# A change to a kernel

A Trainium2 kernel in Tile. Each change is traced through the code before it is run; then its result is given, and at the end why.

## The inputs

From the reference program:

~~~python
D_MODEL = 1024
BATCH = 1
SEQ = 256
DEPTH = 2
CHUNK = 64
N_A = DEPTH // 2
N_B = DEPTH - N_A
N_DENSE = (DEPTH + 1) // 2
N_MOE = DEPTH // 2
GMLP_CHUNK = 128
A_FFN = 6 * D_MODEL
A_HALF = A_FFN // 2
A_GROUPS = 8
A_GROUP_DIM = A_HALF // A_GROUPS
B_HEAD_DIM = 64
B_HEADS = D_MODEL // B_HEAD_DIM
Q_BLOCK = 128
D_FF = ((8 * D_MODEL // 3 + 255) // 256) * 256
N_EXPERTS = 8
TOP_K = 2
D_EXPERT = 7 * D_MODEL // 2
RMS_EPS = 1e-6
NEG_INF = -1e30
DEPTH_2 = 1
MIX_WIDTH = D_MODEL
ATT_HEADS = 8
ATT_HEAD_DIM = 64
ATT_W = ATT_HEADS * ATT_HEAD_DIM
ROPE_DIM = ATT_HEAD_DIM // 4
ROPE_THETA = 500000.0
MOBA_BLOCK = 256
MOBA_TOPK = 3
Q_BLOCK_2 = 64
MLSTM_HEADS = 4
MLSTM_QK_DIM = 64
MLSTM_V_DIM = 128
ML_QK_W = MLSTM_HEADS * MLSTM_QK_DIM
ML_V_W = MLSTM_HEADS * MLSTM_V_DIM
MLSTM_CHUNK = 64
D_FF_2 = 4 * D_MODEL
EPS = 1e-6
IN_SPLITS = (ATT_W, ATT_W, ATT_W, ML_QK_W, ML_QK_W, ML_V_W, ML_V_W, MLSTM_HEADS, MLSTM_HEADS)
_drawn_inputs = setup_inputs
def setup_inputs(seed=0):
    out = dict(first_inputs(seed))
    for name, value in second_inputs(seed + 1).items():
        if name != "x":
            out[name + "_2"] = value
    return out
def setup_inputs(seed=0):
    import zlib
    import numpy as np
    out = dict(_drawn_inputs(seed))
    spreads = {}
    factors = {'kv_norm_g': 8.0,
     'kv_b_f': 2.775,
     'k_norm_g': 2.831,
     'b_norm_g': 3.402,
     'q_norm_g': 8.0,
     'b_igate_2': 64.0,
     'g_mlstm_out_2': 66.917,
     'g_mix_post_2': 54.525,
     'g_mlp_pre_2': 55.826,
     'g_mlp_post_2': 84.64,
     'm_norm_g': 4.067}
    for name, (base, spread) in spreads.items():
        noise = np.random.default_rng([zlib.crc32(name.encode()), seed]).standard_normal(out[name].shape)
        drawn = base * np.exp(spread * noise) if base else spread * noise
        out[name] = __import__('jax').numpy.asarray(drawn.astype(out[name].dtype))
    for name, factor in factors.items():
        out[name] = (out[name] * factor).astype(out[name].dtype)
    return out
~~~

## The kernel

This version passes the check below. Parts that the changes do not touch are left out, as marked.

~~~python
import math
from contextlib import ExitStack
from fractions import Fraction
import numpy as np
import concourse.bass as bass
import concourse.tile as tile
from concourse import mybir
from concourse._compat import with_exitstack
F32 = mybir.dt.float32
F32R = mybir.dt.float32r
I32 = mybir.dt.int32
AF = mybir.ActivationFunctionType
OP = mybir.AluOpType
AX = mybir.AxisListType
D = 1024
KD = D // 128
NT = 2
# ... lines 18 to 23 left out
CAP = 96
# ... lines 25 to 32 left out
):
    nc = tc.nc
    ACT, DVE, PE, POOL = nc.scalar, nc.vector, nc.tensor, nc.gpsimd
    const = ctx.enter_context(tc.tile_pool(name="const", bufs=1))
    small = ctx.enter_context(tc.tile_pool(name="small", bufs=4))
    comm = ctx.enter_context(tc.tile_pool(name="comm", bufs=2))
    wp = ctx.enter_context(tc.tile_pool(name="wp", bufs=3))
# ... lines 40 to 42 left out
    def pi():
        return ps_i.tile([128, 512], F32, name="pi")
    def pt():
        return ps_t.tile([128, 512], F32, name="pt")
    def po():
        return ps_o.tile([128, 512], F32, name="po")
# ... lines 49 to 51 left out
    h = [const.tile([128, D], F32, name=f"h{t}") for t in range(NT)]
    def load_h(t):
        nc.sync.dma_start(h[t], x[0, t * 128:(t + 1) * 128, :])
    g_a = comm.tile([128, D], F32, name="gb")
# ... lines 56 to 61 left out
    first = small.tile([128, 1], F32, name="first", bufs=1)
    ACT.activation(first, ident[:, 0:1], AF.Square)
    POOL.affine_select(ident, ident, pattern=[[1, 128]], compare_op=OP.is_equal, fill=0.0,
                       base=0, channel_multiplier=-1)
    tri = const.tile([128, 128], F32, name="tri")
    POOL.memset(tri, 1.0)
    POOL.affine_select(tri, tri, pattern=[[1, 128]], compare_op=OP.is_ge, fill=0.0,
                       base=0, channel_multiplier=-1)
# ... lines 70 to 73 left out
    POOL.affine_select(maskb, maskb, pattern=[[-1, 128]], compare_op=OP.is_ge,
                       fill=NEG, base=0, channel_multiplier=1)
# ... lines 76 to 85 left out
    def rsqrt(ss, n, inv_d, out=None):
        v = small.tile([128, 32], F32, name="rs_v", bufs=2)[:, :n]
        w = small.tile([128, 32], F32, name="rs_w", bufs=2)[:, :n]
        i = small.tile([128, 32], I32, name="rs_i", bufs=2)[:, :n]
        t = small.tile([128, 32], F32, name="rs_t", bufs=2)[:, :n]
        y = small.tile([128, 32], F32, name="rs_y")[:, :n] if out is None else out
# ... lines 92 to 94 left out
        DVE.tensor_scalar(i, v.bitcast(I32), 1, None, op0=OP.logical_shift_right)
# ... lines 96 to 105 left out
        DVE.scalar_tensor_tensor(y, t, 2.38924456, y, op0=OP.add, op1=OP.mult)
        vyy(v)
        DVE.scalar_tensor_tensor(t, t, -10.0 / 3.0, t, op0=OP.add, op1=OP.mult)
        DVE.scalar_tensor_tensor(y, t, 5.0, y, op0=OP.add, op1=OP.mult)
        return y
    def log_sigmoid(dst, src, shape):
        def tmp(nm):
            return small.tile([128, 32], F32, name=nm, bufs=1)[:, :shape]
        a, e, s, s2, p = tmp("ls_a"), tmp("ls_e"), tmp("ls_s"), tmp("ls_s2"), tmp("ls_p")
        DVE.scalar_tensor_tensor(a, src, -1.0, src, op0=OP.mult, op1=OP.max)
        ACT.activation(e, a, AF.Exp, scale=-1.0)
        DVE.tensor_scalar(s, e, 2.0, None, op0=OP.add)
# ... lines 118 to 125 left out
        DVE.tensor_scalar(a, src, 0.0, None, op0=OP.min)
        DVE.tensor_sub(dst, a, p)
    class Unit:
        def __init__(self, K, N, pieces, kk=None, lazy=False, pool=None, spare=None):
            self.K, self.N, self.pieces, self.pool = K, N, pieces, pool
            self.raws, self.parts, self.done, self.k, self.at, self.ring = [], [], 0, 0, 0, []
            self.kk = 1024 // N if pool is not None or spare is not None else kk or 2048 // N
            while self.k < K and spare != []:
                self.load(spare.pop(0) if spare else None)
            if not lazy:
                self.split()
        def load(self, spare=None):
            N, k0 = self.N, self.k
            k1 = self.k = min(self.K, k0 + self.kk)
            if self.pool is not None:
                raw = comm.tile([128, 1024], F32, name="xn")
            elif spare is not None:
                sp, tag, bufs = spare
                raw = sp.tile([128, 1024], F32, name=tag, bufs=bufs)
            else:
                raw = wp.tile([128, 2048], F32, name="raw", bufs=raw_bufs)
            view = raw[:, :(k1 - k0) * N].rearrange("p (k n) -> p k n", n=N)
            for n0, n1, src in self.pieces:
                queue = nc.sync if self.pool is None else POOL
                queue.dma_start(view[:, :, n0:n1],
                                src[128 * k0:128 * k1, :].rearrange("(k p) n -> p k n", p=128))
            self.raws.append((raw, (k1 - k0) * N))
            self.ring.append(self.pool is None and spare is None)
        def split(self, one=1.0, after=0, sub=DVE):
# ... lines 155 to 160 left out
            for raw, w in self.raws[self.done:]:
                view = raw[:, :w].rearrange("p (k n) -> p k n", n=self.N)
                nk = w // self.N
                for k0 in range(0, nk, ks):
                    k1 = min(nk, k0 + ks)
                    if self.pool is not None:
                        hi = self.pool.tile([128, 1024], F32R, name="yhi", bufs=1)
# ... lines 168 to 171 left out
                    m = (k1 - k0) * self.N
                    hi, lo = (a[:, :m].rearrange("p (k n) -> p k n", n=self.N) for a in (hi, lo))
                    split(hi, lo, view[:, k0:k1], sub, one if len(self.parts) >= after else 1.0)
                    self.parts += [(hi[:, k], lo[:, k]) for k in range(k1 - k0)]
# ... lines 176 to 198 left out
    def proj(ps, xT, unit, K=KD):
        hi, lo = xT
        for k in range(K):
            PE.matmul(ps, hi[:, k, :], unit.hi(k), start=(k == 0), stop=False)
            PE.matmul(ps, hi[:, k, :], unit.lo(k), start=False, stop=False)
            PE.matmul(ps, lo[:, k, :], unit.hi(k), start=False, stop=(k == K - 1))
    def outproj(o, zT, unit, K, first, last, u0=0, mid=None):
        hi, lo = zT
        for ns in ((0,), (1,)) if last else ((0, 1),):
            if ns == (1,) and mid is not None:
                mid()
            for k in range(K):
                st, sp = first and k == 0, last and k == K - 1
                for n in ns:
                    c = slice(n * 512, n * 512 + 512)
                    PE.matmul(o[n], hi[:, k, :], unit.hi(u0 + k)[:, c], start=st, stop=False)
# ... lines 215 to 218 left out
    def transpose_split(hi, lo, src, K):
        for k0 in range(0, K, 4):
            kn = min(4, K - k0)
            p = pt().rearrange("p (k n) -> p k n", k=4)
            for k in range(kn):
                PE.transpose(p[:, k, :], src[:, (k0 + k) * 128:(k0 + k + 1) * 128], ident)
            split(hi[:, k0:k0 + kn, :], lo[:, k0:k0 + kn, :], p[:, :kn, :])
    def transpose_steps(hi, lo, src, K, bank):
        p, n = [], src.shape[0]
        def step(k):
            if k == 0:
                p.append(bank().rearrange("p (k n) -> p k n", k=4))
# ... lines 231 to 234 left out
    def run(steps):
        for f in steps:
            f()
    def gain(src_row, eng=None):
        g = comm.tile([128, D], F32, name="gb")
        bcast_row(g, src_row, eng)
        return g
    def ones_after(x):
        one = small.tile([128, 1], F32, name="one_after", bufs=2)
        DVE.tensor_scalar(one, x, 0.0, 1.0, op0=OP.mult, op1=OP.add)
        return one
    rstd = [None, None]
    def scaled(t, g, o=None, f=None):
        hg = comm.tile([128, D], F32, name="xn")
# ... lines 249 to 256 left out
    def scaled_T(hg):
        hi = comm.tile([128, KD, 128], F32R, name="xThi")
        lo = comm.tile([128, KD, 128], F32R, name="xTlo")
        transpose_split(hi, lo, hg, KD)
        return hi, lo
    def row_rstd(t, scr=None, both=False):
        if t == 0:
            rstd[0] = small.tile([128, NT], F32, name="rstd", bufs=3)
            rstd[1] = small.tile([128, NT], F32, name="rsum", bufs=2)
        scr = comm.tile([128, D], F32, name="xn") if scr is None else scr
        ts = slice(t, t + 1)
        ACT.activation(scr, h[t], AF.Square, accum_out=rstd[1][:, ts])
        if both:
            ts = slice(0, NT)
        if not both or t == NT - 1:
            rsqrt(rstd[1][:, ts], ts.stop - ts.start, 1.0 / D, rstd[0][:, ts])
    def rs(t):
        return rstd[0][:, t:t + 1]
    def prep(t, g, o=None, f=None, both=False):
        xT = scaled_T(scaled(t, g, o, f))
        row_rstd(t, both=both)
# ... lines 278 to 281 left out
    with tc.tile_pool(name="pa", bufs=2) as pa:
        load_h(1)
        units = [Unit(KD, 512, [(0, 512, a_w_in[0][:, A_HALF:A_HALF + 512])], kk=2, lazy=True)]
        xT = [prep(t, g_a, both=True) for t in range(NT)]
# ... lines 286 to 298 left out
        ssv = small.tile([128, 8, 8], F32, name="rk_gt", bufs=1)[:, 0:NT, 0:6]
        for c in range(6):
            un = units[0] if c == 0 else Unit(
                KD, 512, [(0, 512, a_w_in[0][:, A_HALF + 512 * c:A_HALF + 512 * c + 512])], kk=2 if c == 1 else None)
            for t in range(NT):
                p = pi()
# ... lines 305 to 310 left out
            if c == 1:
                g_f = gain(f_norm_g[0])
                p = pt()
# ... lines 314 to 317 left out
        ssum = small.tile([128, NT], F32, name="ssum")
        DVE.reduce_sum(ssum, ssv, axis=AX.X)
        rv = rsqrt(ssum, NT, 1.0 / A_HALF)
        o = [[po(), po()] for _ in range(NT)]
        prev = None
        def a_unit(g):
            return Unit(3, D, [(0, D, a_w_out[0][384 * g:384 * g + 384, :])])
        for g in range(8):
            c = slice(384 * g, 384 * g + 384)
            un = Unit(KD, 384, [(0, 384, a_w_in[0][:, c])], kk=4)
# ... lines 328 to 330 left out
            for t in range(NT):
                p = pi()
# ... lines 333 to 336 left out
            for t in range(NT):
# ... lines 338 to 341 left out
                p = pt()[:, :384]
# ... lines 343 to 365 left out
    def rotary(pool):
# ... lines 367 to 386 left out
        for _ in range(6):
            sc = Fraction(2) ** (11 - math.floor(math.log2(float(left))))
            part = Fraction(math.floor(left * sc)) / sc
            chunks.append(float(part))
            left -= part
        for part in reversed(chunks):
            for a in (alo, ahi.bitcast(F32)):
                DVE.tensor_scalar(pr, a, part, None, op0=OP.mult)
# ... lines 395 to 398 left out
        ACT.activation(sin[:, :, 0, :], acc, AF.Sin, scale=2.0 * math.pi)
        DVE.scalar_tensor_tensor(acc, acc, -1.0, acc, op0=OP.mult, op1=OP.max)
        DVE.tensor_scalar(acc, acc, -1.0, 0.25, op0=OP.mult, op1=OP.add)
        ACT.activation(cos[:, :, 0, :], acc, AF.Sin, scale=2.0 * math.pi)
    with tc.tile_pool(name="pf", bufs=2) as pf:
        g_b = gain(b_norm_g[0])
        o = [[po(), po()] for _ in range(NT)]
        prev = None
        NJ = D_FF // 256
        def f_unit(j):
            return Unit(2, D, [(0, D, f_w_out[0][256 * j:256 * j + 256, :])])
        for j in range(NJ):
            un = Unit(KD, 512, [(0, 256, f_w_in[0][:, 256 * j:256 * j + 256]),
                                (256, 512, f_w_in[0][:, D_FF + 256 * j:D_FF + 256 * j + 256])])
            zs = []
            for t in range(NT):
                p = pi()
# ... lines 416 to 440 left out
    def av_T(dst, p, ncol):
        q = pt()
# ... lines 443 to 457 left out
    def key_rows(pool, name, w, both):
        wa, wb = w[:, 0], w[:, 1]
        p = pt()[:, :256]
        PE.matmul(p, wa[:, 0, :], tri_ones, start=True, stop=False)
        if both:
# ... lines 463 to 469 left out
    def add_row(dst, r, rows, first):
        PE.matmul(dst, pair[:, r:r + 1].to_broadcast([128, 128]), rows, start=first, stop=True)
    def attention(pool, half, qT, kT, vv, o_dst, cum=None, lg_bufs=6):
        sums = [pool.tile([128, 8], F32, name="rs", bufs=4) for _ in range(NT)]
        ps, lgs, pTs, acc = {}, {}, {}, {}
# ... lines 475 to 478 left out
        def products(b, i):
            keys = 128 * (b + 1)
            for s in range(2):
                ps[b, i + s] = po()
            hs = [range(8)[heads(b, i + s)] for s in range(2)]
            for j in range(512 // keys):
                for s in range(2):
                    hh = hs[s][j]
                    pr = slice(64 * s, 64 * s + 64)
                    PE.matmul(ps[b, i + s][:, j * keys:(j + 1) * keys], qT[pr, hh // 2, 128 * b:128 * b + 128],
                              kT[pr, hh // 2, 0:keys], start=True, stop=cum is None)
                for s in range(2):
                    if cum is not None:
                        add_row(ps[b, i + s][:, j * keys:(j + 1) * keys], 8 * half + hs[s][j],
                                cum[0][:, 0:keys], False)
        def scores(b, i):
# ... lines 495 to 498 left out
            p = ps[b, i]
# ... lines 500 to 502 left out
            mx = small.tile([128, 4], F32, name="mx")[:, :nh]
            nm = small.tile([128, 4], F32, name="nm")[:, :nh]
            DVE.reduce_max(mx, p.rearrange("p (j k) -> p j k", j=nh), axis=AX.X)
# ... lines 506 to 518 left out
        def values(b, i):
            pT = pTs[b, i]
            if b not in acc:
                acc[b] = pi()
# ... lines 523 to 532 left out
    def head_T(dst, src, t, scale):
        n = src.shape[-1] // 128
        p = pt().rearrange("p (k n) -> p k n", k=4)[:, :n, :]
# ... lines 536 to 565 left out
    wr = const.tile([128, KD, 8], F32, name="wr")
    POOL.dma_start(wr, m_w_router[0].rearrange("(k p) e -> p k e", p=128))
    before = const.tile([128, 8, 8], F32, name="before")
    POOL.memset(before, 1.0)
    POOL.affine_select(before, before, pattern=[[1, 8], [-1, 8]], compare_op=OP.is_ge, fill=0.0,
                       base=-1, channel_multiplier=0)
    L = const.tile([128, NT, 8], F32, name="L")
    sel = const.tile([128, NT, 8], F32R, name="sel")
    sel1 = const.tile([128, NT, 8], F32, name="sel1")
    mgs = []
    def route(t, xf):
        for k0 in range(0, KD, 4):
            p = pt().rearrange("p (k n) -> p k n", k=4)
            for k in range(4):
                PE.transpose(p[:, k, :], mgs[t][:, (k0 + k) * 128:(k0 + k + 1) * 128], ident)
            if k0 == 0:
                ACT.activation(xf[:, k0:k0 + 4, :], p, AF.Copy)
            else:
                DVE.tensor_copy(xf[:, k0:k0 + 4, :], p)
        p = pt()[:, :8]
        for k in range(KD):
            PE.matmul(p, xf[:, k, :], wr[:, k, :], start=(k == 0), stop=(k == KD - 1))
        Lt = L[:, t, :]
        DVE.tensor_copy(Lt, p)
        gt, eq = (small.tile([128, 8, 8], F32, name=nm, bufs=1) for nm in ("rk_gt", "rk_eq"))
        rank = small.tile([128, 8], F32, name="rank", bufs=1)
        other, own = Lt[:, None, :].to_broadcast([128, 8, 8]), Lt[:, :, None].to_broadcast([128, 8, 8])
        DVE.tensor_tensor(eq, other, own, op=OP.is_equal)
        DVE.tensor_tensor(gt, other, own, op=OP.is_gt)
        DVE.tensor_mul(eq, eq, before)
        DVE.tensor_add(gt, gt, eq)
        DVE.reduce_sum(rank, gt, axis=AX.X)
        DVE.tensor_scalar(sel[:, t, :], rank, 1.5, None, op0=OP.is_le)
        DVE.tensor_scalar(sel1[:, t, :], rank, 0.5, None, op0=OP.is_le)
        return ones_after(rank[:, 0:1])
    ahead_of_moe = ExitStack()
    wx = ahead_of_moe.enter_context(tc.tile_pool(name="wx", bufs=2))
    with tc.tile_pool(name="pb", bufs=2) as pb:
# ... lines 604 to 607 left out
        def project(un, xT, f, N=512, then=None):
            for t in range(NT):
                p = pi()[:, :N]
# ... lines 611 to 614 left out
        gate = [pb.tile([128, D], F32, name=f"gate{t}", bufs=1) for t in range(NT)]
        for c in range(2):
            project(Unit(KD, 512, [(0, 512, b_w_in[0][:, D + 512 * c:D + 512 * c + 512])]), xT,
                    lambda t, p: ACT.activation(gate[t][:, 512 * c:512 * c + 512], p, AF.Sigmoid, scale=rs(t)))
        def head_norm(dst, nh=8, forget=False):
            c0, w = 16 * forget, 64 * nh
            def f(t, p):
# ... lines 622 to 627 left out
                ss = small.tile([128, 8], F32, name="ssh")[:, :nh]
                DVE.reduce_sum(ss, sq.rearrange("p (j k) -> p j k", j=nh), axis=AX.X)
# ... lines 630 to 634 left out
        def q_unit(c):
            return Unit(KD, 512, [(0, 512, b_w_in[0][:, 512 * c:512 * c + 512])])
        def k_unit(h0, h1):
            if h0 == 0:
                return Unit(KD, 16 + 64 * h1, [(0, 16, kv_w[:, 2 * D:2 * D + 16]),
                                               (16, 16 + 64 * h1, kv_w[:, 0:64 * h1])], kk=4)
            return Unit(KD, 64 * (h1 - h0), [(0, 64 * (h1 - h0), kv_w[:, 64 * h0:64 * h1])], kk=4)
        def v_unit(c):
            return Unit(KD, 512, [(0, 512, kv_w[:, D + 512 * c:D + 512 * c + 512])])
# ... lines 644 to 659 left out
            return lambda t: head_T(kT[:, h0 // 2:h1 // 2], ks[c][t], t, cols[:, 8:9])
        un, nxt = nxt, k_unit(4, 10)
        project(un, xT, head_norm(ks[0], 4, True), 272, q_T(0))
        lf = pb.tile([128, NT, 16], F32, name="lf", bufs=1)
        log_sigmoid(lf.rearrange("p a b -> p (a b)"), fx.rearrange("p a b -> p (a b)"), 32)
        cw = row_weights(pb, 5, lf)
        un, nxt = nxt, k_unit(10, 16)
        project(un, xT, head_norm(ks[1], 6), 384, q_T(1))
        un, nxt = nxt, v_unit(0)
        project(un, xT, head_norm(ks[2], 6), 384, k_T(0, 0, 4))
        cq = pb.tile([128, NT, 16], F32, name="cq", bufs=1)
        p = pt()[:, :32].rearrange("p (t n) -> p t n", t=2)
        PE.matmul(p[:, 0, :], tri, lf[:, 0, :], start=True, stop=True)
        PE.matmul(p[:, 1, :], ones, lf[:, 0, :], start=True, stop=False)
        PE.matmul(p[:, 1, :], tri, lf[:, 1, :], start=False, stop=True)
        DVE.tensor_copy(cq, p)
        crows = key_rows(pb, "crows", cw, False)
        vvs = [[], []]
        def val(c):
            def f(t, p):
                vt = pb.tile([128, 512], F32, name="vt", bufs=4)
                ACT.activation(vt, p, AF.Copy, scale=rs(t))
                vvs[c].append(vt)
            return f
        def o_dst(c):
            def f(b, acc, rc):
                tmp = pb.tile([128, 512], F32, name="qk", bufs=4)
                DVE.tensor_mul(tmp.rearrange("p (j k) -> p j k", j=8), acc, rc)
                gs = gate[b][:, 512 * c:512 * c + 512]
                DVE.tensor_mul(gs, gs, tmp)
            return f
        cum = (crows, cq)
        att = [attention(pb, c, qT[c], kT[:, 4 * c:4 * c + 4], vvs[c], o_dst(c), cum, 5) for c in range(2)]
        un, nxt = nxt, v_unit(1)
        project(un, xT, val(0), then=k_T(1, 4, 10))
        for a in att[0]:
            a[0]()
        project(nxt, xT, val(1), then=k_T(2, 10, 16))
        for a0, a1 in zip(att[0], att[1]):
            a0[1]()
            a1[0]()
            a0[2]()
        def wo_unit(c):
            return Unit(4, D, [(0, D, b_w_out[0][512 * c:512 * c + 512, :])])
        o = [[po(), po()] for _ in range(NT)]
        def end_b(t):
            hg = scaled(t, g_m, o[t])
            mgs.append(hg)
        out_project([gate[t][:, 0:512] for t in range(NT)], wo_unit(0),
                    [gate[t][:, 512:1024] for t in range(NT)], wo_unit(1), o, att[1], end_b,
                    lambda: route(0, comm.tile([128, KD, 128], F32, name="gb")))
    if stop == "B":
        return finish()
    with tc.tile_pool(name="pm", bufs=2) as pm:
        iota = pm.tile([128, 4 * CAP], F32, name="iota", bufs=1)[:, :3 * CAP]
        POOL.iota(iota, pattern=[[1, 3 * CAP]], base=0, channel_multiplier=0, allow_small_or_imprecise_dtypes=True)
        stri = pm.tile([128, 128], F32R, name="stri", bufs=1)
        DVE.tensor_sub(stri, tri, ident)
        def t28(nm):
            return pm.tile([128, NT, 8], F32, name=nm, bufs=1)
        def t2(nm):
# ... lines 721 to 747 stand in the diff
            DVE.reduce_max(m1, L, axis=AX.X)
            DVE.tensor_sub(sel2, sel.bitcast(F32), sel1)
            DVE.tensor_mul(x2, sel2, L)
            DVE.reduce_sum(m2, x2, axis=AX.X)
            e2, w1, w2 = t2("e2"), t2("w1"), t2("w2")
            DVE.tensor_sub(e2, m2, m1)
            DVE.tensor_mul(e2, e2, rstd[0])
            ACT.activation(e2, e2, AF.Exp)
            DVE.tensor_scalar(w1, e2, 1.0, None, op0=OP.add)
            DVE.reciprocal(w1, w1)
            DVE.tensor_mul(w2, w1, e2)
            gates = t28("gates")
            DVE.tensor_mul(sel1, sel1, b28(w1))
            DVE.tensor_mul(sel2, sel2, b28(w2))
            DVE.tensor_add(gates, sel1, sel2)
            return cnti, gates
        def col(a, t, e):
# ... lines 765 to 771 stand in the diff
            for i in range(ne):
                xgh = pm.tile([128, KD, 128], F32R, name="xgh", bufs=3)
                xgl = pm.tile([128, KD, 128], F32R, name="xgl", bufs=3)
                for a in (xgh, xgl):
# ... lines 776 to 803 stand in the diff
            for t in range(NT):
                PE.transpose(q[:CAP, 128 * t:128 * t + 128], oh[:, t, :].bitcast(F32), ident)
            ohT = pm.tile([128, 256], F32R, name="ohT", bufs=2)[:CAP]
            if gate is None:
                DVE.tensor_copy(ohT, q[:CAP, :256])
                return ohT
            for t in range(NT):
                PE.matmul(q[:CAP, 256:257], oh[:, t, :].bitcast(F32), gate(t), start=(t == 0), stop=(t == NT - 1))
            gg = small.tile([128, 4], F32, name="nm")[:CAP, 0:1]
            DVE.tensor_copy(ohT, q[:CAP, :256])
            DVE.tensor_copy(gg, q[:CAP, 256:257])
            return ohT, gg
        def w_in_of(e):
            if isinstance(e, int):
                return m_w_in[0, e]
            return m_w_in[0].rearrange("e d n -> (e d) n")[bass.ds(e * D, D), :]
        def w_out_of(e, c):
            if isinstance(e, int):
                return m_w_out[0, e, 512 * c:512 * c + 512, :]
            return m_w_out[0].rearrange("e d n -> (e d) n")[bass.ds(e * D_EXP + 512 * c, 512), :]
        def unit_in(e, c, s, **kw):
            c0 = D_EXP * s + 512 * c
            return Unit(KD, 512, [(0, 512, w_in_of(e)[:, c0:c0 + 512])], **kw)
        def unit_out(e, c, **kw):
            return Unit(4, D, [(0, D, w_out_of(e, c))], **kw)
        zTs = []
        for i in range(2):
            zTs.append([pm.tile([128, 4, 128], F32R, name=f"{nm}{i}", bufs=1) for nm in ("zh", "zl")])
            for a in zTs[i]:
                POOL.memset(a[:, :, CAP:].bitcast(F32), 0.0)
        def y_tiles():
            yh = pm.tile([128, D], F32R, name="yhi", bufs=1)
            yl = pm.tile([128, D], F32R, name="ylo", bufs=1)
            return yh[:CAP], yl[:CAP]
        def more_of(e, gates, base):
            res, steps = gather([e], base)
            run(steps)
            xgT, oh, rg = res[0]
            ohT = back(oh)
            oo = [po(), po()]
            for c in range(7):
                ps = []
                for s in range(2):
                    un = unit_in(e, c, s, pool=pm)
                    ps.append(pi())
                    proj(ps[s], xgT, un)
                    ps[s] = ps[s][:CAP]
                z = pm.tile([128, 512], F32, name="z")[:CAP]
                ACT.activation(z, ps[0], AF.Silu, scale=rg)
                DVE.scalar_tensor_tensor(z, ps[1], rg, z, op0=OP.mult, op1=OP.mult)
                zh, zl = zTs[c % 2]
                run(transpose_steps(zh[:, :, :CAP], zl[:, :, :CAP], z, 4, pt))
                outproj(oo, (zh, zl), unit_out(e, c, pool=pm), 4, c == 0, c == 6)
            yh, yl = y_tiles()
            for n in range(2):
                cs = slice(512 * n, 512 * n + 512)
                split(yh[:, cs], yl[:, cs], oo[n][:CAP])
            for n in range(2):
                for t in range(NT):
                    cs = slice(512 * n, 512 * n + 512)
                    p = pt()
                    PE.matmul(p, ohT[:, 128 * t:128 * t + 128], yh[:, cs], start=True, stop=False)
                    PE.matmul(p, ohT[:, 128 * t:128 * t + 128], yl[:, cs], start=False, stop=True)
                    DVE.scalar_tensor_tensor(h[t][:, cs], p, col(gates, t, e), h[t][:, cs],
                                             op0=OP.mult, op1=OP.add)
        W = w_in_2[0]
        hu = {}
        def ahead():
            hu[0] = Unit(KD, 256, [(0, 256, W[:, 2560:2816])], lazy=True, spare=[])
            hu[1] = Unit(KD, 264, [(0, 264, W[:, 2816:3080])], lazy=True, spare=[])
            hu[2] = Unit(KD, 512, [(0, 512, W[:, 1536:2048])], lazy=True, spare=[])
# ... lines 875 to 881 stand in the diff
            for i, ch in enumerate(chunks):
                order += [("a", i), ("b", i)] + ([("o", i - 1)] if i else [])
            order.append(("o", len(chunks) - 1))
            units, loads = [], []
            for kind, i in order:
                key = chunks[i] + ({"a": (0,), "b": (1,), "o": ()}[kind])
                if key in early:
                    un = early[key]
                else:
                    un = (unit_out if kind == "o" else unit_in)(*key, lazy=True, spare=[])
                un.kk = 2048 // un.N
                loads += [un] * -(-(un.K - un.k) // un.kk)
                units.append(un)
            in_ring = [sum(sum(un.ring) for un in units)]
            loads += ahead()
            pairs = [un for un in units for _ in range(4)]
            at = [0]
            def load_more():
                while loads and in_ring[0] < raw_bufs:
                    loads.pop(0).load()
                    in_ring[0] += 1
            def split_next():
                if at[0] < len(pairs):
                    un = pairs[at[0]]
                    if un.split_piece(held if 2 <= at[0] < 8 else 1.0):
                        in_ring[0] -= 1
                        load_more()
                    at[0] += 1
            load_more()
            for _ in range(split_bufs):
                split_next()
            state, gt, acc = {}, {}, []
            steps, res = [], []
            def in_pair(p, xgT, un, q):
                hi, lo = xgT
                for k in (2 * q, 2 * q + 1):
                    PE.matmul(p, hi[:, k, :], un.hi(k), start=(k == 0), stop=False)
                    PE.matmul(p, hi[:, k, :], un.lo(k), start=False, stop=False)
                    PE.matmul(p, lo[:, k, :], un.hi(k), start=False, stop=(k == KD - 1))
            def out_mms(oo, zT, un, k, c, ns):
                hi, lo = zT
                mms = []
                for n in ns:
                    cs = slice(n * 512, n * 512 + 512)
                    mms.append((oo[n], hi[:, k, :], un.hi(k)[:, cs], c == 0 and k == 0, False))
                    mms.append((oo[n], hi[:, k, :], un.lo(k)[:, cs], False, False))
                for n in ns:
                    cs = slice(n * 512, n * 512 + 512)
                    mms.append((oo[n], lo[:, k, :], un.hi(k)[:, cs], False, c == 6 and k == 3))
                return mms
            def y_split(e, n):
                yh, yl = state["y"]
                gg = state["back", e][1]
                cs = slice(512 * n, 512 * n + 512)
                ACT.activation(yh[:, cs], state["oo"][n][:CAP], AF.Copy, scale=gg)
                DVE.scalar_tensor_tensor(yl[:, cs], state["oo"][n][:CAP], gg, yh[:, cs].bitcast(F32),
                                         op0=OP.mult, op1=OP.subtract)
            def y_back(e, n):
                yh, yl = state["y"]
                ohT = state["back", e][0]
                cs = slice(512 * n, 512 * n + 512)
                for t in range(NT):
                    for y in (yh, yl):
                        PE.matmul(acc[NT * n + t], ohT[:, 128 * t:128 * t + 128], y[:, cs],
                                  start=(e == 0 and y is yh), stop=(e == 7 and y is yl))
            for (kind, i), un in zip(order, units):
                e, c = chunks[i]
                if kind != "o":
                    xgT, oh, rg = got[e]
                    bank = pi()
                    p = bank[:CAP]
                    for q in range(4):
                        in_pair(bank, xgT, un, q)
                        if kind == "a" and q == 3:
                            z = state["z"] = pm.tile([128, 512], F32, name="z")[:CAP]
                            ACT.activation(z, p, AF.Silu, scale=rg)
                        if kind == "b" and q == 3:
                            z = state["z"]
                            DVE.scalar_tensor_tensor(z, p, rg, z, op0=OP.mult, op1=OP.mult)
                        if i == 1 and kind == "a" and q == 1:
                            run(tr)
                            gt["cnti"], gt["gates"] = weights()
                        split_next()
                    if kind == "a" and c == 1 and e > 0:
                        for n in range(2):
                            if not acc:
                                acc += [po() for _ in range(4)]
                            y_back(e - 1, n)
                    if kind == "b":
                        zh, zl = state["zT", i] = zTs[i % 2]
                        tr = transpose_steps(zh[:, :, :CAP], zl[:, :, :CAP], z, 4, pi)
                    continue
                nxt = chunks[i + 1] if i + 1 < len(chunks) else None
                final = nxt is None
                if c == 0:
                    state["oo"] = [pt(), pt()]
                oo, zT = state["oo"], state.pop(("zT", i))
                if nxt is not None:
                    n_e, n_c = nxt
                    where = {}
# ... lines 982 to 992 stand in the diff
                    where[11] = lambda tr=tr: run(tr)
                    m = 0
                    for k in range(4):
                        for o_, st_, mv, a, z_ in out_mms(oo, zT, un, k, c, (0, 1)):
                            PE.matmul(o_, st_, mv, start=a, stop=z_)
                            m += 1
# ... lines 999 to 1005 stand in the diff
                        for n in range(2):
                            y_split(e, n)
                else:
                    state["y"] = y_tiles()
                    for n in range(2):
                        for k in range(4):
                            for o_, st_, mv, a, z_ in out_mms(oo, zT, un, k, c, (n,)):
                                PE.matmul(o_, st_, mv, start=a, stop=z_)
                            if n == k:
                                hu[0].split_piece()
                        if n == 1:
                            over = nc.values_load(gt["cnti"][0:1, 0:1], min_val=0, max_val=256)
                        y_split(e, n)
                    for n in range(2):
                        y_back(e, n)
                        for t in range(NT):
# ... lines 1022 to 1038 stand in the diff
                    more_of(e, gates, base)
        xT = [prep(t, g_pre) for t in range(NT)]
    ahead_of_moe.close()
    if stop == "M":
        return finish()
    def post(t, o, g, pool, tag, bufs):
        tmp, ss = [], small.tile([128, 2], F32, name="ss2")
        for n in range(2):
            scr = pool.tile([128, 512], F32, name=tag, bufs=bufs)
            ACT.activation(scr, o[n], AF.Square, accum_out=ss[:, n:n + 1])
            tmp.append(pool.tile([128, 512], F32, name=tag, bufs=bufs))
            DVE.tensor_mul(tmp[n], o[n], g[:, 512 * n:512 * n + 512])
        s1 = small.tile([128, 1], F32, name="ss")
        DVE.tensor_add(s1, ss[:, 0:1], ss[:, 1:2])
        r = rsqrt(s1, 1, 1.0 / D)
        def add(n):
            c = slice(n * 512, n * 512 + 512)
            DVE.scalar_tensor_tensor(h[t][:, c], tmp[n], r, h[t][:, c], op0=OP.mult, op1=OP.add)
        return add
    with tc.tile_pool(name="ph", bufs=2) as ph:
        def one(shape, nm, dt=F32):
            return ph.tile(shape, dt, name=nm, bufs=1)
        gml = one([128, 512], "gml")
        bcast_row(gml, g_mlstm_out_2[0:1, :])
        bif = one([128, 8], "bif")
        bcast_row(bif[:, 0:4], b_igate_2[0:1, :])
        bcast_row(bif[:, 4:8], b_fgate_2[0:1, :])
        mqT, mkT = one([128, 2, 256], "mqT"), one([128, 2, 256], "mkT")
        qT, kT = one([128, 4, 256], "qT"), one([128, 4, 256], "kT")
        g_up = gain(g_mlp_pre_2[0:1, :])
        def sec_of(c0, c1, f, un=None):
            un = un.split() if un else Unit(KD, c1 - c0, [(0, c1 - c0, W[:, c0:c1])])
            for t in range(NT):
                p = pi()[:, :c1 - c0]
                proj(p, xT[t], un)
                f(t, p)
        def keep(dst, name):
            def f(t, p):
                s = ph.tile([128, 512], F32, name=name)
                ACT.activation(s, p, AF.Copy, scale=rs(t))
                dst.append(s)
            return f
        mo = [one([128, 512], f"mo{t}") for t in range(NT)]
        gif = one([128, NT, 8], "gif")
        def o_gate(t, p):
            w = 256 if p.shape[-1] == 264 else 0
            ACT.activation(mo[t][:, w:w + 256], p[:, :256], AF.Sigmoid, scale=rs(t))
            if w:
                DVE.scalar_tensor_tensor(gif[:, t, :], p[:, 256:], rs(t), bif, op0=OP.mult, op1=OP.add)
                DVE.tensor_mul(mo[t], mo[t], gml)
        sec_of(2560, 2816, o_gate, hu[0])
        sec_of(2816, 3080, o_gate, hu[1])
        ms = []
        sec_of(1536, 2048, keep(ms, "sb"), hu[2])
        lfm = one([128, NT, 4], "lfm")
        fpre = one([128, NT, 4], "fpre")
        DVE.tensor_copy(fpre, gif[:, :, 4:8])
        log_sigmoid(lfm.rearrange("p a b -> p (a b)"), fpre.rearrange("p a b -> p (a b)"), 8)
        gw = row_weights(ph, 6, lfm, gif[:, :, 0:4])
        mv = []
        sec_of(2048, 2560, keep(mv, "mv"))
        for t in range(NT):
            q = pt().rearrange("p (k n) -> p k n", k=4)
            for k in range(4):
                PE.transpose(q[:, k, :], ms[t][:, 128 * k:128 * k + 128], ident)
            ts = slice(128 * t, 128 * t + 128)
            ACT.activation(mqT[:, :, ts], q[:, 0:2, :], AF.Copy)
            DVE.tensor_copy(mkT[:, :, ts], q[:, 2:4, :])
        Bt = one([128, NT, 4], "Bt")
        p = pt()[:, :8].rearrange("p (t n) -> p t n", t=2)
# ... lines 1109 to 1136 left out
        def m_scores(b, hs):
            keys = 128 * (b + 1)
            nh = 512 // keys
            pg = po()
            pq = {hh % 2: po() for hh in range(4)[hs]}
# ... lines 1142 to 1145 left out
            for c, hh in zip(cols, range(4)[hs]):
# ... lines 1147 to 1150 left out
            for c, hh in zip(cols, range(4)[hs]):
# ... lines 1152 to 1154 left out
            DVE.reduce_max(mx, pg.rearrange("p (j k) -> p j k", j=nh), axis=AX.X)
            DVE.tensor_scalar(mx, mx, 0.0, None, op0=OP.max)
            nmx = small.tile([128, 4], F32, name="mx")[:, :nh]
# ... lines 1158 to 1171 left out
        mixed = [one([128, D], f"mixed{t}") for t in range(NT)]
# ... lines 1173 to 1176 left out
        DVE.tensor_tensor(rden, rden, enm, op=OP.max)
        DVE.reciprocal(rden, rden)
        accm = {}
        def m_values(b, hs):
            sT = ph.tile([128, 512], F32, name="pT")
            av_T(sT, Es[b, hs.start], 512)
            if b not in accm:
                accm[b] = pi()
# ... lines 1185 to 1189 left out
            if hs.start == b:
                ss = small.tile([128, 4], F32, name="ssh")
# ... lines 1192 to 1197 left out
                f = small.tile([128, 4], F32, name="hf")
# ... lines 1199 to 1210 left out
        o = [[po(), po()] for _ in range(NT)]
        def wo2(c):
            return Unit(4, D, [(0, D, w_out_2[0][512 * c:512 * c + 512, :])])
        hgs = []
        def end_h(t):
            hgs.append(scaled(t, g_up, f=post(t, o[t], g_post, ph, "lg", 6)))
            row_rstd(t, mixed[t], True)
# ... lines 1218 to 1221 left out
        held = ones_after(xT[1][1][:, KD - 1, 127:128].bitcast(F32))
    if stop == "H":
        return finish()
    with tc.tile_pool(name="pu", bufs=2) as pu:
        g_post = gain(g_mlp_post_2[0:1, :])
        o = [[po(), po()] for _ in range(NT)]
        prev = None
        def u_unit(j):
            return Unit(4, D, [(0, D, w_down_2[0][512 * j:512 * j + 512, :])])
        for j in range(8):
            un = Unit(KD, 512, [(0, 512, w_up_2[0][:, 512 * j:512 * j + 512])], lazy=True)
            un.split(held if j == 1 else 1.0)
            zs = []
            for t in range(NT):
                p = pi()
# ... lines 1237 to 1264 left out
def kernel(**inputs):
# ... lines 1266 to 1274 left out
    out = nc.dram_tensor("out_0_dram", (1, 256, D), F32, kind="ExternalOutput").ap()
# ... lines 1276 to 1279 left out
~~~

## The check

Each version is built for the chip and then run in the instruction-level simulator with its race detector on. The run must end, and the outputs must be finite and agree with the reference within bounds. A version can fail by a data race, a semaphore race, a deadlock, NaN or inf, wrong values, a read of memory that it has not written, or a refusal by the build. The simulator fills memory that was never written with NaN and refuses most reads of bytes that still belong to an earlier tile. Tile gives a tile its slot at its first write; tiles of one tag take their slots in the order in which the code first writes them, while other ready work may be reordered; a deadlock over slots is found when the kernel is built.

## Change 1, to the kernel above

~~~diff
--- before.py
+++ after.py
@@ -721,27 +721,34 @@
             return pm.tile([128, NT], F32, name=nm, bufs=1)
         def b28(a):
             return a[:, :, None].to_broadcast([128, NT, 8])
-        held = route(1, pm.tile([128, KD, 128], F32, name="yhi", bufs=1))
-        pos = small.tile([128, 8, 8], F32, name="rk_eq", bufs=1)[:, 0:NT, :]
-        p = pt()[:, :24].rearrange("p (t n) -> p t n", t=3)
+        pos = small.tile([128, 32], F32, name="ls_p", bufs=1)[:, :16].rearrange("p (t e) -> p t e", t=NT)
         ones_r = tri1[:, 128:256]
-        PE.matmul(p[:, 0, :], stri, sel[:, 0, :], start=True, stop=True)
-        PE.matmul(p[:, 1, :], ones_r, sel[:, 0, :], start=True, stop=False)
-        PE.matmul(p[:, 1, :], stri, sel[:, 1, :], start=False, stop=True)
-        PE.matmul(p[:, 2, :], ones_r, sel[:, 0, :], start=True, stop=False)
-        PE.matmul(p[:, 2, :], ones_r, sel[:, 1, :], start=False, stop=True)
-        DVE.tensor_copy(pos, p[:, 0:2, :])
         xn = []
-        for t in range(NT):
+        def tile_0():
+            p = pt()[:, :8]
+            PE.matmul(p, stri, sel[:, 0, :], start=True, stop=True)
+            DVE.tensor_copy(pos[:, 0, :], p)
+            rows_of(0)
+        def rows_of(t):
             nh_ = comm.tile([128, D], F32R, name="xThi")
             nl_ = comm.tile([128, D], F32R, name="xTlo")
             split(nh_, nl_, mgs[t])
             xn.append((nh_, nl_))
-        for t in range(NT):
-            row_rstd(t, pm.tile([128, D], F32, name="yhi", bufs=1), both=True)
+        def tile_1():
+            p = pt()[:, :16].rearrange("p (t n) -> p t n", t=2)
+            PE.matmul(p[:, 0, :], ones_r, sel[:, 0, :], start=True, stop=False)
+            PE.matmul(p[:, 0, :], stri, sel[:, 1, :], start=False, stop=True)
+            DVE.tensor_copy(pos[:, 1, :], p[:, 0, :])
+            PE.matmul(p[:, 1, :], ones_r, sel[:, 0, :], start=True, stop=False)
+            PE.matmul(p[:, 1, :], ones_r, sel[:, 1, :], start=False, stop=True)
+            DVE.tensor_copy(counts, p[:, 1, :])
+            rows_of(1)
+            for t in range(NT):
+                row_rstd(t, pm.tile([128, D], F32, name="yhi", bufs=1), both=True)
+        counts = pm.tile([128, 8], F32, name="counts", bufs=1)
         def weights():
             cnt = pm.tile([128, 1], F32, name="cnt", bufs=1)
-            DVE.reduce_max(cnt, p[:, 2, :], axis=AX.X)
+            DVE.reduce_max(cnt, counts, axis=AX.X)
             cnti = pm.tile([128, 1], I32, name="cnti", bufs=1)
             DVE.tensor_copy(cnti, cnt)
             m1, m2, sel2, x2 = t2("m1"), t2("m2"), t28("sel2"), t28("x2")
@@ -765,7 +772,7 @@
             if isinstance(e, int):
                 return a[:, t, e:e + 1]
             return a[:, t, bass.ds(e, 1)]
-        def gather(es, base, bank=pt):
+        def gather(es, base, bank=pt, halves=False):
             ne = len(es)
             oh = pm.tile([128, NT, 2, CAP], F32R, name="oh")
             xg = []
@@ -776,28 +783,45 @@
                     POOL.memset(a[:, :, CAP:].bitcast(F32), 0.0)
                 xg.append((xgh, xgl))
             rg = small.tile([128, 4], F32, name="mx")
-            def hot():
-                for t in range(NT):
+            def hot(ts=range(NT)):
+                for t in ts:
                     for i, e in enumerate(es):
                         DVE.tensor_scalar(oh[:, t, i, :], iota[:, base:base + CAP], col(pos, t, e),
                                           col(sel.bitcast(F32), t, e), op0=OP.is_equal, op1=OP.mult)
-            def group(k0):
-                p = bank()[:, :4 * CAP].rearrange("p (k i n) -> p k i n", k=2, i=2)
+            ps = {}
+            def part(k0, t):
+                if t == 0:
+                    ps[k0] = bank()[:, :4 * CAP].rearrange("p (k i n) -> p k i n", k=2, i=2)
                 for k in range(2):
                     c = slice(128 * (k0 + k), 128 * (k0 + k) + 128)
-                    for t in range(NT):
-                        for s in range(2):
-                            PE.matmul(p[:, k, :ne, :], xn[t][s][:, c], oh[:, t, :ne, :],
-                                      start=(t == 0 and s == 0), stop=(t == 1 and s == 1))
+                    for s in range(2):
+                        PE.matmul(ps[k0][:, k, :ne, :], xn[t][s][:, c], oh[:, t, :ne, :],
+                                  start=(t == 0 and s == 0 and k == 0), stop=(t == 1 and s == 1),
+                                  skip_group_check=True)
+            def group(k0, ts=range(NT)):
+                for t in ts:
+                    part(k0, t)
+                p = ps[k0]
                 for i in range(ne):
                     split(xg[i][0][:, k0:k0 + 2, :CAP], xg[i][1][:, k0:k0 + 2, :CAP], p[:, :, i, :])
-            def factors():
+            def factors(bank=bank):
                 q = bank()
                 for i in range(ne):
                     for t in range(NT):
                         PE.matmul(q[:CAP, i:i + 1], oh[:, t, i, :].bitcast(F32), rs(t), start=(t == 0), stop=(t == NT - 1))
                 DVE.tensor_copy(rg[:CAP, :ne], q[:CAP, :ne])
             res = [(xg[i], oh[:, :, i, :], rg[:CAP, i:i + 1]) for i in range(ne)]
+            if halves:
+                def head():
+                    hot((0,))
+                    for k0 in range(0, KD, 2):
+                        part(k0, 0)
+                def tail():
+                    hot((1,))
+                    for k0 in range(0, KD, 2):
+                        group(k0, (1,))
+                    factors(pt)
+                return res, [head, tail]
             return res, [hot] + [(lambda k0=k0: group(k0)) for k0 in range(0, KD, 2)] + [factors]
         def back(oh, bank=pt, gate=None):
             q = bank()
@@ -875,7 +899,7 @@
             for u, kk in zip(range(3), (8, 4, 4)):
                 hu[u].kk = kk
             return [hu[u] for u in range(3) for _ in range(8 // hu[u].kk)]
-        def experts(early, first):
+        def experts(early, first, held):
             got = dict(enumerate(first))
             chunks = [(e, c) for e in range(8) for c in range(7)]
             order = []
@@ -982,11 +1006,11 @@
                     if n_c == 1:
                         gate = lambda t, e=n_e: gt["gates"][:, t, e:e + 1]
                         where[5] = lambda e=n_e: state.__setitem__(("back", e), back(got[e][1], pi, gate))
-                    if n_e % 2 == 1 and n_e < 7 and n_c in (2, 3):
+                    if n_e % 2 == 0 and n_c in (2, 3):
                         if n_c == 2:
-                            r, st = gather([n_e + 1, n_e + 2], 0, pi)
-                            steps = st
-                            got[n_e + 1], got[n_e + 2] = r
+                            es = [q for q in (n_e + 1, n_e + 2) if q < 8]
+                            r, steps = gather(es, 0, pi)
+                            got.update(zip(es, r))
                             where[3] = steps[0]
                         else:
                             where[5] = steps[5]
@@ -999,7 +1023,7 @@
                             if m in where:
                                 where[m]()
                         split_next()
-                    if n_e % 2 == 1 and n_e < 7 and n_c >= 3:
+                    if n_e % 2 == 0 and n_c >= 3:
                         steps[n_c - 2]()
                     if c == 6:
                         state["y"] = y_tiles()
@@ -1022,17 +1046,21 @@
                             cs = slice(512 * n, 512 * n + 512)
                             DVE.tensor_add(h[t][:, cs], acc[NT * n + t], h[t][:, cs])
             return over, gt["gates"]
+        tile_0()
+        first, steps = gather([0], 0, po, True)
+        steps[0]()
+        held = route(1, pm.tile([128, KD, 128], F32, name="yhi", bufs=1))
+        tile_1()
         early = {(0, c, s): unit_in(0, c, s, lazy=True) for c, s in ((0, 0), (0, 1), (1, 0))}
         xg, y = [(pm, "xgh", 3), (pm, "xgl", 3)], [(pm, "ylo", 1), (pm, "yhi", 1)]
         gbs, xns, wxs = [(comm, "gb", 2)] * 2, [(comm, "xn", 2)] * 2, [(wx, "st", 2)] * 2
-        for e, c, spare in ((0, 4, xg + y), (1, 4, wxs + gbs), (2, 3, xns + [(pm, "st", 1)])):
-            early[e, c, 0] = unit_in(e, c, 0, lazy=True, spare=spare)
+        for e, c, s, spare in ((0, 2, 1, xg + y), (1, 4, 0, wxs + gbs), (2, 3, 0, xns + [(pm, "st", 1)])):
+            early[e, c, s] = unit_in(e, c, s, lazy=True, spare=spare)
         g_pre = gain(g_mix_pre_2[0:1, :])
         g_post = gain(g_mix_post_2[0:1, :])
-        first, steps = gather([0, 1], 0)
-        run(steps)
+        steps[1]()
         with tc.manual_schedule(engines={mybir.EngineType.PE, mybir.EngineType.Activation, mybir.EngineType.DVE}):
-            over, gates = experts(early, first)
+            over, gates = experts(early, first, held)
         with tc.If(over > CAP, preferred_fallthrough_block=False):
             for base in (CAP, 2 * CAP):
                 with tc.For_i(0, 8, 1) as e:
~~~

### Trace

1. The hunks, in order.
   - Prologue: `held = route(1, ...)` moves down. `pos` moves from tag `rk_eq` to `ls_p`. The three-slice `pt` bank becomes one `pt` of 8 columns in `tile_0` and one of 16 in `tile_1`. `counts` ([128, 8], tag `counts`) is new in `pm`, and `weights` reduces it.
   - `gather`: `hot(ts)`, `part`, `group(k0, ts)`, `factors(bank)`, and a `halves` form with `head` and `tail`. Matmuls get `start` only at `k == 0` and carry `skip_group_check=True`.
   - `experts` takes `held`. Gathers move to even `n_e`.
   - Driver: `gather([0], 0, po, True)`. The spare over `xgh/xgl/ylo/yhi` goes to unit (0,2,1), not (0,4,0).

2. Names and order. The calls run `tile_0()`, `gather([0])`, `steps[0]()`, `route(1)`, `tile_1()`, the early units, the gains, `steps[1]()`, then `experts`. `counts` is bound below `tile_1` but before any call. `tile_0` reads `sel[:, 0, :]`, written by `route(0, ...)` inside `out_project`, and `mgs[0]`, which `end_b` appends. `head` reads `xn[0]`, `pos[:, 0]` and `sel[:, 0]`, all written by then. `tail` reads `xn[1]`, `pos[:, 1]`, and `rs(t)` from the `row_rstd` in `tile_1`. Every producer precedes its reader.

3. Does `pos` survive in `ls_p`, bufs=1? Its last readers are `hot` in `experts` and in `more_of`. The next `ls_p` is in the `ph` pool's `log_sigmoid`, after both. The old `rk_eq` would have been rewritten by `route(1)`, which now follows `pos`. The view `[:, :16]` as (t 2, e 8) has the required size.

4. Is `tile_1`'s bank safe? `p[:, 0]` runs start then accumulate, and DVE copies it out. Only then does `p[:, 1]` use `start=True`, clearing bits of the whole bank. The finished slice loses its bits, not its data, and has already been copied. Tile orders the DVE read and the PE write of one bank. `counts` comes from ones·sel0 + ones·sel1, the old slice 2.

5. The open groups. Trip k0=0, t=0: k=0, s=0 starts; k=0, s=1 adds; k=1, s=0 has `start=False`. Would k=1 add onto stale contents? The Trainium skill's PSUM page says the starting matmul clears the bits of its 2 KiB bank on the quadrants it writes, and a matmul without the flag overwrites where the bit is clear. The stationary `xn[t][s][:, c]` has 128 columns, so all four quadrants clear. k=0 covers columns 0..95 (ne=1) or 0..191; k=1 starts at column 192. The columns are disjoint, 384 floats fit the 512-float bank, so k=1, s=0 overwrites and k=1, s=1 adds. At t=1 nothing starts, so both slices accumulate. A second start at k=1 would not have damaged k=0 in the old order; here it would at t=1, and the `k == 0` term prevents it.

6. Can another start hit these banks between `head` and `tail`? `head` takes four `po` banks, k0=0,2,4,6. `o = [[po(), po()] for _ in range(NT)]` shows four can be live. `route(1)` and `tile_1` use `pt`; `factors(pt)` avoids a fifth `po`. Banks needed from `o[1]` free after `end_b(1)`, which depends on nothing in `head`. The next `po()` is `acc` in `experts`, after `tail` splits all four. There is no wait cycle.

7. Unwritten reads with ne=1: `oh[:, t, 0]` is written for t=0 in `head` and t=1 in `tail`. Matmuls read `oh[:, t, :1, :]`, and `split` reads `p[:, :, 0, :]`. `factors` writes `q[:CAP, 0:1]` and copies just that. The columns past CAP in `xgh` and `xgl` are set by the POOL memset. Nothing reads i=1.

8. `xgh`/`xgl`, three slots each. First writes: expert 0's memset, then the DMA for unit (0,2,1). At `n_e=0, n_c=2` the gather of [1,2] needs two slots: one is free, the other holds the spare. Is the spare consumed by then? The order is a0 b0 a1 b1 o0 a2 b2 o1. That gather is set up inside o1 (i=1, nxt=(0,2)), after b2, whose `in_pair` used every part of unit (0,2,1). So all its splits precede the memset. With unit (0,4,0) the slots would still have been held, which is why the key changed. Expert 0 keeps its slot through b6.

9. Later gathers. n_e=2 takes [3,4] while expert 2 holds one slot; those of 0 and 1 are finished. n_e=4 takes [5,6]. n_e=6 takes `es=[7]`, 8 being filtered. For every gather, factors come at n_c=3 and groups at n_c=3..6 through `steps[n_c - 2]`, indices 1..4. The last is in o5, after b6; a7, the first use of `got[1]`, comes next.

10. `oh`, two slots: gather 3 (n_e=2) reuses expert 0's slot, whose `back` ran at nxt=(0,1). Gather 4 reuses that of [1,2]; `back` for 2 was at nxt=(2,1), and `rg` for 1 and 2 lives in `mx`. `mx` has four buffers; the fifth `rg` (expert 7) replaces expert 0's. None is needed again.

11. `yhi`, bufs=1: route's `xf`, two `row_rstd` scratches, then the spare's fourth piece, in code order. `ylo` and `yhi` next serve `y_tiles` at c==6, long after unit (0,2,1) is split. Four 1024-wide pieces with kk=2 cover K=8. The `early` key (0,2,1) matches `chunks[2] + (1,)`.

12. `more_of` calls `gather([e], base)` with defaults: five shared steps plus `factors` on `pt`. `hot()` iterates both t. `held` reaches `split_next` as a parameter, and the tile was written in `route(1)`. `counts` adds 32 bytes a partition; a total cannot be formed as pool lines are left out. The `skip_group_check` keyword's definition is not printed.

13. Weighing. The riskiest new access is the k=1 matmul without a start flag in a `po` bank left open from `head` to `tail`. It is closed by `start=(t == 0 and s == 0 and k == 0)`, with 128 output partitions and disjoint columns. The second risk, the slot under unit (0,2,1), is closed by b2 preceding o1. No fault was found; the forecast is that the version passes.

Verdict before the run: it passes the check (chance of passing: 83 in 100).

### Result

The version passed the check.

## Why change 1 passed

A near version deadlocked:

~~~text
DeadlockException: Deadlock detected!
Tile xgh_5879 (needed by I-5881, InstMemset from kernel.py::783) is waiting for a slot of tag 'xgh' (without tag= or offset=, a tile's tag is its name) of pool 'pm' (bufs=3); all of that tag's slots are held by xgh_5316, xgh_5422, xgh_5875.
Tile xgl_5880 (needed by I-5882, InstMemset from kernel.py::783) is waiting for a slot of tag 'xgl' (without tag= or offset=, a tile's tag is its name) of pool 'pm' (bufs=3); all of that tag's slots are held by xgl_5317, xgl_5424, xgl_5876.
[cut]
~~~

From that version to this one:

~~~diff
--- before.py
+++ after.py
@@ -722,5 +722,5 @@
         def b28(a):
             return a[:, :, None].to_broadcast([128, NT, 8])
-        pos = small.tile([128, 8, 8], F32, name="rk_eq", bufs=1)[:, 0:NT, :]
+        pos = small.tile([128, 32], F32, name="ls_p", bufs=1)[:, :16].rearrange("p (t e) -> p t e", t=NT)
         ones_r = tri1[:, 128:256]
         xn = []
~~~

The weakest place is the lifetime of `pos`. `tile_0()` now writes `pos[:, 0, :]` before `route(1, ...)`, `tile_1` writes `pos[:, 1, :]` after it, and `hot` reads the first half in `head`, before `route(1, ...)`, and `pos` again after `tile_1`. `route` asks for `small` tags `rk_gt` and `rk_eq`, each `bufs=1`.

The line that keeps it right puts `pos` under `name="ls_p"`. Its earlier user, `log_sigmoid` in the attention part, has finished, and the next one comes after the experts.

The near version differs only there, with `pos` under `rk_eq`. The `eq` of `route(1)` must wait for `pos` to be released. That release waits for the second half of `pos`, which needs `sel[:, 1, :]`, which `route(1)` computes from `eq`. This cycle follows from the code. The printed message names only `xgh` and `xgl` waits. These are likely downstream: `xgh_5879` is likely the second tile of the gather of [1, 2], and the three holders expert 0's tile, the spare piece and that gather's first tile. None can be released while routing stands still. A `rk_eq` wait, if reported, lies in the cut part.

In the kernel before the change `route(1)` ran before `pos` was written, so `rk_eq` was free for it.

On a chip. No chip run of this version is shown, and a pass in the simulator leaves that open.

The trace in hindsight. The forecast was right. Step 3 decided it: `pos` under `ls_p`, with no later user of that tag until its last reader is done. One clause there is false: "would have been rewritten by `route(1)`". Under `rk_eq` nothing is overwritten; the write of `eq` waits for the slot, and the build stops in a deadlock. Step 13 ranked the open PSUM groups and the slot under unit (0,2,1) as the riskiest and left out this tag. Step 6 rests on the left-out declaration of the `po` pool; the pass settles that its banks suffice. The pass also settles the `skip_group_check` keyword and the space doubt of step 12 for the build.

To carry over. When a call that uses a `bufs=1` tag is moved between the first write and the last access of another tile of that tag, check whether the earlier tile's remaining accesses depend on what that call computes from its own tile of that tag; if they do, the slot wait is a cycle, and the printed message may name only tags downstream of it.
